# A change to a kernel

A Trainium2 kernel in raw Bass. Each change is traced through the code before it is run; then its result is given, and at the end why.

## The inputs

From the reference program:

~~~python
D_MODEL = 1024
BATCH = 1
SEQ = 256
DEPTH = 2
GLA_HEADS = 4
GLA_DK = 128
GLA_DV = 128
GLA_LOWRANK = 16
GLA_GATE_NORM = 16.0
GLA_CHUNK = 64
MOBA_HEADS = 8
MOBA_HD = 64
MOBA_BLOCK = 256
MOBA_TOPK = 3
MOBA_QCHUNK = 64
ROPE_THETA = 10000.0
MLSTM_HEADS = 4
MLSTM_DQK = 64
MLSTM_DV = 128
MLSTM_CHUNK = 64
MLSTM_CONV = 4
D_FF = 4 * D_MODEL
N_BRANCH = 3
EPS = 1e-6
GLA_K = GLA_HEADS * GLA_DK
GLA_V = GLA_HEADS * GLA_DV
MOBA_W = MOBA_HEADS * MOBA_HD
MLSTM_QK = MLSTM_HEADS * MLSTM_DQK
MLSTM_V = MLSTM_HEADS * MLSTM_DV
IN_SPLITS = (GLA_K, GLA_K, GLA_V, GLA_V, GLA_LOWRANK,
             MOBA_W, MOBA_W, MOBA_W,
             MLSTM_QK, MLSTM_QK, MLSTM_V, MLSTM_V, MLSTM_HEADS, MLSTM_HEADS,
             N_BRANCH * D_MODEL)
D_IN = sum(IN_SPLITS)
DEPTH_2 = 1
N_HEADS = 8
QK_NOPE_DIM = 64
QK_ROPE_DIM = 32
V_HEAD_DIM = 64
Q_LORA_RANK = 256
KV_LORA_RANK = 256
ATTN_WIDTH = N_HEADS * V_HEAD_DIM
Q_BLOCK = 128
FOURIER_GROUPS = 8
FOURIER_GROUP_DIM = 64
N_ADA = 6
def setup_inputs(seed=0):
    out = dict(first_inputs(seed))
    for name, value in second_inputs(seed + 1).items():
        if name != "x":
            out[name + "_2"] = value
    return out
def setup_inputs(seed=0):
    import zlib
    import numpy as np
    out = dict(_drawn_inputs(seed))
    spreads = {}
    factors = {'gla_a_b': 8.0,
     'gla_norm_g': 5.998,
     'moba_qn_g': 8.0,
     'moba_kn_g': 8.0,
     'mlstm_i_b': 8.0,
     'mlstm_norm_g': 6.968,
     'gate_b': 8.0,
     'b_ada_2': 6.652,
     'g_norm_mix_2': 8.0,
     'g_q_lat_2': 8.0,
     'g_kv_lat_2': 8.0,
     'w_uq_2': 8.0,
     'w_uk_2': 8.0,
     'b_gates_2': 8.0,
     'g_norm_ffn_2': 8.0,
     'b_router_group_2': 8.0,
     'b_router_expert_2': 8.0,
     'g_norm_final_2': 7.956,
     'b_ada_final_2': 2.842}
    for name, (base, spread) in spreads.items():
        noise = np.random.default_rng([zlib.crc32(name.encode()), seed]).standard_normal(out[name].shape)
        drawn = base * np.exp(spread * noise) if base else spread * noise
        out[name] = __import__('jax').numpy.asarray(drawn.astype(out[name].dtype))
    for name, factor in factors.items():
        out[name] = (out[name] * factor).astype(out[name].dtype)
    return out
~~~

## The kernel

This version passes the check below. Parts that the changes do not touch are left out, as marked.

~~~python
from contextlib import ExitStack
import numpy as np
import concourse.bass as bass
from concourse import mybir
F32 = mybir.dt.float32
F32R = mybir.dt.float32r
BF16 = mybir.dt.bfloat16
U8 = mybir.dt.uint8
I32 = mybir.dt.int32
ALU = mybir.AluOpType
ACT = mybir.ActivationFunctionType
AX_X = mybir.AxisListType.X
P = 128
T = 256
NT = T // P
D = 1024
KD = D // P
DEPTH = 2
L = 64
NC = T // L
W = 512
EPS = 1e-6
NEG = -1e30
FF_CHUNKS = 4 * D // W
# ... lines 25 to 36 left out
LAYER_UNITS = 16 * 2 + 6 + 4 + 4 * FF_CHUNKS
BLOCK2_UNITS = 12 + 2 + 4 + 4
DENSE_UNITS = DEPTH * LAYER_UNITS + BLOCK2_UNITS
UNITS = DENSE_UNITS + 3 * EXPERTS
DENSE_HALVES, HALVES = 2 * DENSE_UNITS, 2 * UNITS
HID_BASE = 2 * DEPTH * FF_CHUNKS
SORT_BASE = KD // 2 * (2 * DEPTH + 2)
# ... lines 44 to 60 left out
B2_AT, B2_N = offsets(B2_COLS)
CONST_AT, CONST_N = offsets(CONST_COLS)
MOE_AT, MOE_N = offsets(MOE_COLS)
LOW, HIGH, MID, SPARE = (4, 5), (0, 1), (2, 3), (6, 7)
PAIRED = [(4 * (g // 2) + g % 2, 4 * (g // 2) + g % 2 + 2) for g in range(H8 // 2)]
SIGNALS = """
dve act pool
hi lo used
landed0 landed1 landed2 landed3
ld_x ld_const ld_small ld_c ld_gate ld_rows ld_dft ld_ada0 ld_ada1 st_out
ones_set
rows_squared rows_mean rows_rsqrt row0_scaled row1_scaled
norm_turned norm_hi norm_lo
narrow_hi narrow_lo narrow_sum narrow_read narrow_turned
acc0 evac0 evac1 gate_sum gate_done
gla_up gla_abs gla_log gla_cum gla_exp gla_turned gla_scaled gla_kt gla_ke gla_at gla_masked
gla_kv gla_state gla_out gla_copied gla_var gla_rs gla_silu gla_y
rope_sq rope_var rope_scaled rope_done
moba_turned moba_qk
sm_score sm_max sm_exp sm_turned sm_copied sm_weighed sm_out
ml_set ml_turned ml_filled ml_conv ml_abs ml_log ml_w2 ml_iw ml_em ml_exp ml_spread ml_spread_read ml_cols
ml_kturned ml_kw ml_vx ml_kv ml_state ml_q ml_pick ml_gap ml_decay ml_score ml_weighed
ml_out ml_var ml_rs ml_o ml_y
br_turned br_hi br_lo br_prod br_sum
mix_turned mix_hi mix_lo x_sum
ff_relu ff_hid hid_turned hid_hi hid_lo
# ... lines 87 to 93 stand in the diff
ot_turned ot_copied y_hi y_lo
fin_row
""".split()
class Line:
    def __init__(self, e, sems, own):
        self.e, self.sems, self.own = e, sems, own
        self.told, self.passed, self.before = {}, {}, None
        self.half = 0
    def wait_ge(self, sem, value):
        if value > self.passed.get(sem, 0):
            self.e.wait_ge(self.sems[sem], value)
            self.passed[sem] = value
    def in_turn(self):
        if self.before:
            self.wait_ge(*self.before)
    def tell(self, ins, sem=None, chain=True):
        sem = sem or self.own
        ins.then_inc(self.sems[sem], 1)
        self.told[sem] = self.told.get(sem, 0) + 1
        if chain:
            self.before = (sem, self.told[sem])
class Pe(Line):
    def mm(self, out, lhsT, rhs, start=True, stop=True, sem=None):
        ins = self.e.matmul(out, lhsT, rhs, start=start, stop=stop, skip_group_check=True)
        if sem:
            ins.then_inc(self.sems[sem], 1)
    def turn(self, out, in_, ident, sem=None):
        ins = self.e.transpose(out, in_, ident)
        if sem:
            ins.then_inc(self.sems[sem], 1)
class Scalar(Line):
    def act(self, out, in_, func=ACT.Copy, sem=None, chain=True, **kw):
        if chain:
            self.in_turn()
        self.tell(self.e.activation(out, in_, func, **kw), sem, chain)
class Vector(Line):
    def tt(self, out, a, b, op, sem=None, chain=True):
        if chain:
            self.in_turn()
        self.tell(self.e.tensor_tensor(out, a, b, op), sem, chain)
    def ts(self, out, a, s1, s2, op0, op1=None, sem=None):
        self.in_turn()
        if op1 is None:
            self.tell(self.e.tensor_scalar(out, a, s1, None, op0), sem)
        else:
            self.tell(self.e.tensor_scalar(out, a, s1, s2, op0, op1), sem)
    def stt(self, out, a, s, b, op0, op1, sem=None):
        self.in_turn()
        self.tell(self.e.scalar_tensor_tensor(out=out, in0=a, scalar=s, in1=b, op0=op0, op1=op1), sem)
    def copy(self, out, a, sem=None):
        self.in_turn()
        self.tell(self.e.tensor_copy(out, a), sem)
    def reduce(self, out, a, op, sem=None, negate=None):
        self.in_turn()
        self.tell(self.e.tensor_reduce(out, a, AX_X, op, negate=negate), sem)
    def recip(self, out, a, sem=None):
        self.in_turn()
        self.tell(self.e.reciprocal(out, a), sem)
    def fill(self, out, v, sem=None):
        self.in_turn()
        self.tell(self.e.memset(out, v), sem)
    def scan(self, out, a, b, op0, op1, sem=None):
# ... lines 156 to 161 stand in the diff
CHUNKS = (0, 4, 1, 7, 5, 2, 8, 3, 6, 9) + tuple(range(10, 16))
PLACE = {c: n for n, c in enumerate(CHUNKS)}
CHUNK_HALVES = KD // 2
STREAM = CHUNK_HALVES * len(CHUNKS)
TURNS = (4, 5, 0)
def turn_banks(place):
    return tuple(TURNS[(NT * place + t) % 3] for t in range(NT))
def layer_order():
    order, step = [], [0]
    pieces = {n: CHUNK_HALVES for n in range(2)}
    def stream(n=1):
        for _ in range(n):
            if step[0] < STREAM:
                order.append("stream")
                step[0] += 1
                continue
            for b in pieces:
                if pieces[b]:
                    if f"turn{b}" in order:
                        order.append(f"branch{b}")
                        pieces[b] -= 1
                    break
    def made(c):
        return c is None or step[0] > CHUNK_HALVES * (PLACE[c] + 1)
    gla = [None] * 4 + [0] * 2 + [1] * 6 + [2] * 3 + [3] * 4
    mlstm = [7] * 11 + [8] * 4 + [9] * 8
# ... lines 188 to 205 left out
def block2_order():
    order, fill = [], ["stream"] * 16 + ["branch"] * 4
    order += ["stream"] * 4 + ["lat", "kr", "stream", "lat", "krturn", "stream", "stream", "latturn", "stream", "qkv"]
    for n in range(6):
        order += (["rot"] if n < 2 else []) + ["fourier", fill.pop(0)]
    for n in range(15):
        order.append("mla")
        if len(fill) > 1:
            order.append(fill.pop(0))
    return order + ["turn"] + fill + ["last"] * 3 + ["mix01", "last"]
ORDER2 = block2_order()
def build_program(nc, wall, wexp, moe, wada, small, gate_b, rows2, consts, dft, pos, c, x_in, out):
    with ExitStack() as ctx:
        def sb(name, shape, dt=F32):
            return ctx.enter_context(nc.sbuf_tensor(name, shape, dt))
# ... lines 221 to 223 left out
        X = sb("X", [P, NT, D])
# ... lines 225 to 234 left out
        cact = sb("cact", [P, KD])
# ... lines 236 to 238 left out
        g_at, G = nc.sbuf_base, sb("G", [P, NT, 3 * D])
        s_at, S = nc.sbuf_base, sb("S", [P, 5632])
        MS = sb("MS", [P, 2592])
        PS = ctx.enter_context(nc.psum_tensor("PS", [P, 8, W], F32))
        sems = {n: ctx.enter_context(nc.semaphore("s_" + n)) for n in SIGNALS}
        Gf = G[:, :, :].rearrange("p t n -> p (t n)")
        ada_rows = Gf[:, 0:4 * D].rearrange("p (c w) -> p c w", w=W)
# ... lines 246 to 266 left out
        xs = S[:, 0:NT * D].rearrange("p (t d) -> p t d", t=NT)
        mix = PR[:, 0:NT * D].rearrange("p (t d) -> p t d", t=NT)
        relu, hid = chunk(0), chunk(1)
        ada_stage, ada_acc = proj(4, 4), proj(8)[:, 0:W]
# ... lines 271 to 284 left out
        def sm_pt(n, g):
            a = S[:, 0:2 * W] if n < DEPTH else Gf[:, 4096:5120]
# ... lines 287 to 314 left out
        gates2 = PR[:, 0:NT * 2 * D].rearrange("p (t n) -> p t n", t=NT)
# ... lines 316 to 323 left out
        mix2 = PR[:, 6144:6144 + NT * D].rearrange("p (t d) -> p t d", t=NT)
# ... lines 325 to 327 left out
        before = MS[:, 1024 + MOE_AT["before"][0]:1024 + MOE_AT["before"][1]]
# ... lines 329 to 333 left out
        xs_hi = rounded("xs_hi", [P, NT, D], s_at, 2048)
        xs_lo = rounded("xs_lo", [P, NT, D], g_at, 4096)
# ... lines 336 to 343 left out
        def load_unit(e, u):
            e.dma_start(stage[:, u % STAGES, :], wall[u:u + 1, :, :].rearrange("o p n -> p (o n)")).then_inc(
                sems[f"landed{u % STAGES}"], 16)
# ... lines 347 to 415 left out
        def norm_dve(v, n):
            v.wait_ge("rows_squared", 2 * n + 2)
            v.ts(st[:, 2:4], st[:, 0:2], 1.0 / D, EPS, ALU.mult, ALU.add, sem="rows_mean")
# ... lines 419 to 425 left out
        def norm_gain_dve(v, n, i):
            v.wait_ge("rows_squared", 2 * n + 2)
            v.ts(st[:, 2:4], st[:, 0:2], 1.0 / D, EPS, ALU.mult, ALU.add, sem="rows_mean")
# ... lines 429 to 431 left out
            for t in range(NT):
                v.stt(xs[:, t, :], X[:, t, :], st[:, 2 + t:3 + t], gain, ALU.mult, ALU.mult, sem="row1_scaled" if t else "row0_scaled")
# ... lines 434 to 450 left out
        def raw_turn_dve(v, n, i, gain):
            for b in (2 * i, 2 * i + 1):
                v.wait_ge("norm_hi", 4 * n + b + 1)
                for k in (2 * b, 2 * b + 1):
                    v.stt(a_lo[:, k, :], PS[:, (SPARE + MID)[b], (k % 2) * T:(k % 2 + 1) * T], gain[:, k:k + 1],
                          r32(a_hi[:, k, :]), ALU.mult, ALU.subtract, sem="norm_lo" if k % 2 else None)
        def mean_dve(v, n):
            v.wait_ge("rows_squared", 2 * n + 2)
            v.ts(st[:, 2:4], st[:, 0:2], 1.0 / D, EPS, ALU.mult, ALU.add, sem="rows_mean")
        def diagonal_dve(v):
            mean_dve(v, 2 * DEPTH)
            v.wait_ge("rows_rsqrt", 2 * DEPTH + 1)
            for t in range(NT):
                v.ts(diag[:, t, :], ident, row_scale(t), None, ALU.mult, sem="row1_scaled" if t else "row0_scaled")
        def diagonal_pe(p):
            p.wait_ge("rows_added", FF_CHUNKS)
# ... lines 467 to 473 left out
        def diagonal_turn_act(a):
            n, shift = 2 * DEPTH, cond[:, 0:8]
# ... lines 476 to 480 left out
        def diagonal_turn_dve(v):
            n, shift = 2 * DEPTH, cond[:, 0:8]
            for b in range(KD // 2):
                v.wait_ge("norm_hi", 4 * n + b + 1)
                for k in (2 * b, 2 * b + 1):
                    v.stt(a_lo[:, k, :], PS[:, (SPARE + MID)[b], (k % 2) * T:(k % 2 + 1) * T], shift[:, k:k + 1],
# ... lines 487 to 491 left out
        def norm_turn_pe(p, n):
            p.wait_ge("ld_const", 16)
            p.wait_ge("row0_scaled", n - 2 * DEPTH + 1)
            p.wait_ge("row1_scaled", n - 2 * DEPTH + 1)
# ... lines 496 to 510 left out
        def norm_turn_dve(v, n, scale, bias=None):
            for b in range(KD // 2):
                v.wait_ge("norm_hi", 4 * n + b + 1)
                for k in (2 * b, 2 * b + 1):
                    ps = PS[:, b, (k % 2) * T:(k % 2 + 1) * T]
                    if bias is None:
                        v.stt(a_lo[:, k, :], ps, scale[:, k:k + 1], r32(a_hi[:, k, :]), ALU.mult, ALU.subtract,
                              sem="norm_lo" if k % 2 else None)
                    else:
                        v.stt(a_lo[:, k, :], ps, bias[:, k:k + 1], r32(a_hi[:, k, :]), ALU.add, ALU.subtract,
# ... lines 521 to 527 left out
        def narrow_groups(use):
            if use < DEPTH:
                return lay("wsm").rearrange("p (k n) -> p k n", k=KD), ((0, 16, 0), (16, MH, 32), (20, MH, 64)), 64 + MH
            name, n = (("wkr", ROPE2), ("wr", 36))[use - DEPTH]
            return b2(name).rearrange("p (k n) -> p k n", k=KD), ((0, n, 0),), n
        def narrow_weights_act(a, use, later=0):
            src, groups, width = narrow_groups(use)
            hi, lo = narrow_views(width)
            a.wait_ge("ld_small", 16 * (min(use, DEPTH) + 1))
# ... lines 537 to 541 left out
            for x, n, row in groups:
                a.act(hi[:, :, row:row + n], src[:, :, x:x + n], sem="narrow_hi" if x + n in (24, ROPE2, 36) else None)
        def narrow_weights_dve(v, use):
            src, groups, width = narrow_groups(use)
            hi, lo = narrow_views(width)
            v.wait_ge("narrow_hi", use + 1)
            for x, n, row in groups:
                v.tt(lo[:, :, row:row + n], src[:, :, x:x + n], r32(hi[:, :, row:row + n]), ALU.subtract,
                     sem="narrow_lo" if x + n in (24, ROPE2, 36) else None)
        def narrow_pe(p, use, norm):
# ... lines 552 to 557 left out
            if use < DEPTH:
# ... lines 559 to 573 left out
        def narrow_tokens_dve(v, use):
            n = narrow_groups(use)[2]
            v.wait_ge("narrow_sum", use + 1)
            v.copy(MS[0:n, 0:T], PS[0:n, 6, 0:T], sem="narrow_read")
            v.wait_ge("narrow_turned", use - DEPTH + 1)
        def sums0(l, n):
            return (16 + 6 + FF_CHUNKS + 1) * l + n
# ... lines 581 to 610 left out
        def stream_dve(v, l):
            for n in range(16):
                banks = turn_banks(n)
                for half in range(CHUNK_HALVES):
# ... lines 615 to 618 left out
                    elif half == CHUNK_HALVES - 1:
# ... lines 620 to 627 left out
                        v.stt(G[:, 0, cols], PS[:, banks[0], :], row_scale(0), G[:, 1, cols], ALU.mult, ALU.add, sem="gate_sum")
                        v.wait_ge("used", v.half + 1)
                        v.stt(G[:, 1, cols], PS[:, banks[1], :], row_scale(1), G[:, 1, cols], ALU.mult, ALU.add, sem="gate_sum")
# ... lines 631 to 635 left out
        def gla_pe(p, l):
# ... lines 637 to 642 left out
            for src in range(2):
                evac_done(p, l, src)
                for b in range(2):
                    if src == 0:
# ... lines 647 to 649 left out
                    for j in range(2):
                        for t in range(NT):
                            p.turn(PS[:, 6 + b, (2 * j + t) * P:(2 * j + t + 1) * P],
                                   chunk(src)[:, t, (2 * b + j) * P:(2 * b + j + 1) * P], ident,
# ... lines 654 to 719 left out
        def gla_dve(v, l):
# ... lines 721 to 723 left out
            v.stt(gE1, gB, -1.0, gB, ALU.mult, ALU.max, sem="gla_abs")
# ... lines 725 to 727 left out
            v.stt(gB, gB, 0.0, gE1, ALU.min, ALU.subtract)
# ... lines 729 to 734 left out
            for src in range(2):
                v.wait_ge("gla_exp", 2 * l + src + 1)
                for b in range(2):
                    v.wait_ge("gla_turned", 4 * l + 2 * src + b + 1)
                    cols = slice(b * W, (b + 1) * W)
                    ps = PS[:, 6 + b, :]
                    if src == 0:
                        v.stt(gE1[:, cols], ps, float(GD) ** -0.5, gE1[:, cols], ALU.mult, ALU.mult, sem="gla_scaled")
# ... lines 743 to 747 left out
            v.fill(gB, 0.0)
            yield
            for t in range(NT):
                v.wait_ge("gla_at", 2 * l + t + 1)
                v.in_turn()
                v.tell(v.e.copy_predicated(heads(gat[:, t, :], GH), gm8[:, :].unsqueeze(1).broadcast_to([P, GH, P]),
                                           heads(PS[:, 6 + t, :], GH)), "gla_masked")
                yield
            for cix in range(NC - 1):
                v.wait_ge("gla_kv", 3 * l + cix + 1)
                bank = 6 + cix % 2
                if cix == 0:
                    v.copy(gS[0], PS[:, bank, :], sem="gla_state")
                else:
                    for h in range(GH):
                        hc = slice(h * P, (h + 1) * P)
                        v.stt(gS[cix][:, hc], gS[cix - 1][:, hc], gdec[:, h * NC + cix:h * NC + cix + 1], PS[:, bank, hc],
# ... lines 765 to 767 left out
            for t in range(NT):
                v.wait_ge("gla_out", 2 * l + t + 1)
                v.copy(gout, PS[:, 6 + t, :], sem="gla_copied")
# ... lines 771 to 891 left out
        def softmax_dve(v, n, dst, scale, causal, score):
# ... lines 893 to 899 left out
            for t in range(NT):
# ... lines 901 to 904 left out
                for g in range(4):
# ... lines 906 to 909 left out
                    if causal:
                        v.wait_ge("sm_turned", at + g - 1)
                        cm = const("cmask")[:, T - keys:T].unsqueeze(1).broadcast_to([P, 2, keys])
                        v.stt(pv, ps, scale, cm, ALU.mult, ALU.add)
# ... lines 914 to 1059 left out
        def mlstm_dve(v, l):
            yield
            v.wait_ge("ml_filled", 2 * l + 2)
            for g in range(4):
                v.ts(qk[:, g, :], pad[:, g, 0:T], conv[:, g, 0:1], None, ALU.mult)
                for j in range(1, 4):
                    v.stt(qk[:, g, :], pad[:, g, j:j + T], conv[:, g, j:j + 1], qk[:, g, :], ALU.mult, ALU.add,
# ... lines 1067 to 1074 left out
            v.stt(mtmp, b_, -1.0, b_, ALU.mult, ALU.max, sem="ml_abs")
            yield
            v.wait_ge("ml_log", l + 1)
            v.stt(mtmp, b_, 0.0, mtmp, ALU.min, ALU.subtract)
# ... lines 1079 to 1084 left out
            v.fill(st[0:MH, 120:121], 0.0)
            v.copy(bl.unsqueeze(2), c4(b_)[:, :, L - 1:L])
# ... lines 1087 to 1093 left out
            v.copy(iwa[:, T:T + 4], st[0:MH, 132:136], sem="ml_iw")
# ... lines 1095 to 1099 left out
            v.copy(st[:, 144:168], PS[:, MID[0], 0:24])
# ... lines 1101 to 1104 left out
            v.fill(vx[:, :, :, MV:MV + 1], 1.0, sem="ml_set")
# ... lines 1106 to 1109 left out
            for cix in range(NC - 1):
                v.wait_ge("ml_kv", 3 * l + cix + 1)
                bank = MID[cix % 2]
                if cix == 0:
                    v.copy(mS[0].rearrange("p g v -> p (g v)"), PS[:, bank, 0:258], sem="ml_state")
                else:
                    for pr in range(2):
                        v.stt(mS[cix][:, pr, :], mS[cix - 1][:, pr, :], iwb[:, pr, T + cix:T + cix + 1],
                              PS[:, bank, pr * 129:(pr + 1) * 129], ALU.mult, ALU.add, sem="ml_state" if pr else None)
                yield
            for t in range(NT):
                v.wait_ge("ml_pick", 2 * l + t + 1)
                v.tt(dm, ml_cols[:, 0, t, :].unsqueeze(2).broadcast_to([P, MH, P]), heads(PS[:, MID[0], :], MH), ALU.subtract)
                v.stt(dm, dm, 0.0, const("lmask").unsqueeze(1).broadcast_to([P, MH, P]), ALU.min, ALU.add, sem="ml_gap")
# ... lines 1124 to 1133 left out
                v.copy(den.rearrange("p (j b o) -> p j b o", j=2, o=1), o2[:, :, :, MV:MV + 1])
                v.stt(den, den, -1.0, den, ALU.mult, ALU.max)
# ... lines 1136 to 1157 left out
        def turn_rows_pe(p, i, src, banks):
            for b in range(2):
                for j in range(2):
                    for t in range(NT):
                        k = 2 * b + j
                        p.turn(PS[:, banks[b], (2 * j + t) * P:(2 * j + t + 1) * P], src[:, t, k * P:(k + 1) * P], ident,
# ... lines 1164 to 1184 left out
        def branch_dve(v, b, first, acc, gate, gates_done, banks, sums):
            v.wait_ge("gate_done", gates_done)
            for nh in range(2):
# ... lines 1188 to 1190 left out
                gs = [gate[:, t, b * D + nh * W:b * D + (nh + 1) * W] for t in range(NT)]
# ... lines 1192 to 1197 left out
                if not first:
                    for t in range(NT):
                        v.tt(acc[:, t, cols], acc[:, t, cols], gs[t], ALU.add, sem="br_sum" if t else None)
                spent_dve(v)
                yield
        def mix_turn_pe(p, src, half, sums):
            p.wait_ge("br_sum", sums)
            for b in (2 * half, 2 * half + 1):
                for j in range(2):
                    for t in range(NT):
                        k = 2 * b + j
                        p.turn(PS[:, (MID + SPARE)[b], (2 * j + t) * P:(2 * j + t + 1) * P], src[:, t, k * P:(k + 1) * P], ident,
# ... lines 1210 to 1219 left out
        def mix_pe(p, n, src, sums, pairs, last=()):
            for half in range(2):
                for nh in range(2):
                    if nh and not half:
                        mix_turn_pe(p, src, 1, sums)
# ... lines 1225 to 1270 left out
        def down_pe(p, nk, hi, lo, first, final):
            accs = [[PS[:, 2 * t, :], PS[:, 2 * t + 1, :]] for t in range(NT)]
            for k in range(nk):
                half_ready(p)
                if not (final and k == nk - 1):
                    product(p, accs, hi, lo, k, [(0, W), (W, D)], first and k == 0, False, True)
# ... lines 1277 to 1298 left out
                a.wait_ge("hid_turned", 2 * i + b + 1)
                a.act(hi[:, 2 * b:2 * b + 2, :].rearrange("p k t -> p (k t)"), PS[:, SPARE[b], :], sem="hid_hi")
        def hid_turn_dve(v, i):
            hi, lo = hid_cols(i)
            for b in range(2):
                v.wait_ge("hid_hi", 2 * i + b + 1)
                v.tt(lo[:, 2 * b:2 * b + 2, :].rearrange("p k t -> p (k t)"), PS[:, SPARE[b], :],
                     r32(hi[:, 2 * b:2 * b + 2, :].rearrange("p k t -> p (k t)")), ALU.subtract, sem="hid_lo")
        def hid_ready(p, i):
            p.wait_ge("hid_hi", 2 * (i + 1))
            p.wait_ge("hid_lo", 2 * (i + 1))
        def ada_pe(p, j):
            p.wait_ge("ada_sum", j + 1)
            if j < FF_CHUNKS:
                for i in range(4):
                    p.mm(PS[:, 6, i:i + 1], ada_acc[:, i * P:(i + 1) * P], ones[:, 0:1], sem="ada_spread" if i == 3 else None)
            else:
                p.mm(PS[:, 7, :], ones[:, :], ada_acc, sem="ada_spread")
        def ada_act(a, j):
            if j < FF_CHUNKS:
                a.wait_ge("ada_spread", j + 1)
                a.act(ada_cols[:, 4 * j:4 * j + 4], PS[:, 6, 0:4], sem="ada_read")
        def ada_dve(v, j):
            v.wait_ge("act", 1)
            for k in range(KD):
                src = ada_stage[:, k * W:(k + 1) * W]
# ... lines 1325 to 1331 stand in the diff
                if k % 2:
                    yield
        def ada_rows_dve(v, j):
# ... lines 1335 to 1342 stand in the diff
                p.wait_ge("ada_read", min(i, FF_CHUNKS))
                p.wait_ge("rows_added", i - FF_CHUNKS)
                hid_turn_pe(p, i)
            for cl in range(FF_CHUNKS):
                i = FF_CHUNKS * l + cl
                if cl + 1 < FF_CHUNKS:
                    up_pe(p, None, 2 * i + 2, lambda: turn(i))
                hid_ready(p, i)
                if i + 1 == 2 * FF_CHUNKS:
                    p.wait_ge("ff_relu", 2 * i + 2)
                    gain_rows_pe(p, 8, LOW)
                for k, _ in enumerate(down_pe(p, 4, *hid_cols(i), cl == 0, cl == FF_CHUNKS - 1)):
                    if k == 1:
                        ada_pe(p, i)
                    if k == 2 and cl + 2 == FF_CHUNKS:
                        turn(i + 1)
        def ff_act(a, l):
            def hidden(i):
                for t in range(NT):
                    if t == 0:
                        a.wait_ge("acc0", sums0(l, 22 + i - FF_CHUNKS * l + 1))
                    else:
                        a.wait_ge("used", a.half + 1)
                    a.wait_ge("ff_hid", 2 * i)
                    a.wait_ge("rows_rsqrt", 2 * l + 2)
                    a.act(relu[:, t, :], PS[:, (LOW if i % FF_CHUNKS else HIGH)[t], :], ACT.Relu, scale=row_scale(t), sem="ff_relu")
            spent_act(a)
            raw_turn_act(a, 2 * l + 1, 1, lay("g2"))
            a.wait_ge("norm_lo", 8 * l + 8)
            a.in_turn()
# ... lines 1373 to 1380 stand in the diff
            spent_act(a)
            for cl in range(FF_CHUNKS):
                i = FF_CHUNKS * l + cl
                if cl + 1 < FF_CHUNKS:
                    spent_act(a, 2)
                    hid_turn_act(a, i)
                    spent_act(a)
                    hidden(i + 1)
                    spent_act(a)
                spent_act(a, 2)
                ada_act(a, i)
                spent_act(a)
                if cl + 2 == FF_CHUNKS:
                    hid_turn_act(a, i + 1)
                spent_act(a)
                if l + 1 == DEPTH and cl == 3:
                    for k in range(2):
                        a.wait_ge("ang_set", k + 1)
                        a.act(rope2[:, k, :], Gf[:, 5312 + 32 * k:5344 + 32 * k], ACT.Sin, sem="ang_sin")
        def ff_dve(v, l):
            def hidden(i):
                for t in range(NT):
                    v.wait_ge("ff_relu", 2 * i + t + 1)
                    v.wait_ge("hid_turned", 2 * i)
                    v.tt(hid[:, t, :], relu[:, t, :], relu[:, t, :], ALU.mult, sem="ff_hid")
# ... lines 1406 to 1409 left out
            hidden(FF_CHUNKS * l)
            spent_dve(v)
            for cl in range(FF_CHUNKS):
                i = FF_CHUNKS * l + cl
                ada = ada_dve(v, i)
                if cl + 1 < FF_CHUNKS:
# ... lines 1416 to 1420 left out
                        spent_dve(v)
                        next(ada, None)
                else:
                    whole(ada)
                spent_dve(v, 2)
                ada_rows_dve(v, i)
                spent_dve(v)
                if cl + 2 == FF_CHUNKS:
                    hid_turn_dve(v, i + 1)
                if cl + 1 < FF_CHUNKS:
                    spent_dve(v)
                if l + 1 == DEPTH and cl == 1:
                    cond_dve(v)
                if l + 1 == DEPTH and cl == 2:
                    angles_dve(v)
            for n in range(2):
                if n == 0:
                    v.wait_ge("acc0", sums0(l + 1, 0))
                else:
                    v.wait_ge("used", v.half + 1)
                for t in range(NT):
                    cols = slice(n * W, (n + 1) * W)
                    v.tt(X[:, t, cols], PS[:, 2 * t + n, :], X[:, t, cols], ALU.add, sem="x_sum")
                if l + 1 == DEPTH:
                    v.wait_ge("gain_rows", 1)
                    for t in range(NT):
# ... lines 1447 to 1452 stand in the diff
                    g.wait_ge("x_sum", 8 * l + 4)
                g.wait_ge("ada_sum", j)
                for u in range(2):
                    g.e.dma_start(ada_stage[:, u * UNIT:(u + 1) * UNIT],
                                  wada[2 * j + u:2 * j + u + 1, :, :].rearrange("o p n -> p (o n)")).then_inc(
                        sems[f"ld_ada{u}"], 16)
        OPERANDS = ((0, 3, ga_hi, ga_lo, SPARE), (2, 9, h_hi, h_lo, MID), (1, 4, at_hi, at_lo, SPARE))
        MIX_PAIRS = (HIGH, LOW)
        def branch_banks(n):
            return [turn_banks(16 + 2 * n + nh) for nh in range(2)]
        def layer_pe(p, l):
            p.wait_ge("ld_const", 16)
            for i in range(2):
                raw_turn_pe(p, 2 * l, i, (("ada_read", FF_CHUNKS * l), ("x_sum", 8 * l - 2 + 2 * i)) if l else (("ld_x", 16),))
            bank_free = {}
            parts = dict(stream=stream_pe(p, l, bank_free), gla=gla_pe(p, l), moba=moba_pe(p, l), mlstm=mlstm_pe(p, l))
            for n, (_, _, hi, lo, _) in enumerate(OPERANDS):
                def ready(j, n=n):
                    return (("br_hi", 6 * l + 2 * n + j + 1), ("br_lo", 6 * l + 2 * n + j + 1))
                parts[f"branch{n}"] = branch_pe(p, hi, lo, ready, bank_free, branch_banks(n), 6 * l + 2 * n)
            turn_after = ((("gla_y", 2 * l + 2), ("moba_qk", 4 * l + 4)), (("ml_y", 2 * l + 2),), (("sm_out", 2 * l + 2),))
            for name in ORDER:
                if name in parts:
                    next(parts[name], None)
                elif name == "narrow":
                    narrow_pe(p, l, 2 * l)
                elif name.startswith("turn"):
# ... lines 1480 to 1483 left out
                elif name == "mix01":
# ... lines 1485 to 1488 left out
        def layer_act(a, l):
# ... lines 1490 to 1499 left out
            a.e.dma_start(G[:, 1, :], gate_b[l:l + 1, :].broadcast_to([P, 3 * D])).then_inc(sems["ld_gate"], 16)
            narrow_weights_act(a, l)
            parts = dict(stream=stream_act(a, l), gla=gla_act(a, l), moba=moba_act(a, l), mlstm=mlstm_act(a, l))
            for name in ORDER:
                if name in parts:
                    next(parts[name], None)
                elif name.startswith("turn"):
                    n = int(name[4:])
                    turn_rows_act(a, 3 * l + n, OPERANDS[n][2], OPERANDS[n][4])
                elif name.startswith("branch"):
                    spent_act(a)
                elif name == "mix01":
# ... lines 1512 to 1514 left out
        def layer_dve(v, l):
# ... lines 1516 to 1523 left out
            parts = dict(stream=stream_dve(v, l), gla=gla_dve(v, l), rope=rope_dve(v, l), moba=moba_dve(v, l),
                         mlstm=mlstm_dve(v, l))
            for n, (b, _, _, _, _) in enumerate(OPERANDS):
                parts[f"branch{n}"] = branch_dve(v, b, n == 0, mix, G, 12 * l + 12, branch_banks(n), sums0(l, 16 + 2 * n))
            for name in ORDER:
                if name in parts:
                    next(parts[name], None)
                elif name == "narrow":
                    v.wait_ge("narrow_sum", l + 1)
                    scales = MS[0:64 + MH, 0:T]
                    v.copy(scales, PS[0:64 + MH, 7, 0:T])
                    v.tt(fix[0:16, 0:T], PS[0:16, 6, 0:T], scales[0:16, :], ALU.mult)
                    v.tt(lf_row, PS[64:64 + MH, 6, 0:T], scales[64:64 + MH, :], ALU.mult)
                    v.tt(li_row, PS[32:32 + MH, 6, 0:T], scales[32:32 + MH, :], ALU.mult, sem="narrow_read")
                    v.fill(pad[:, :, 0:3], 0.0, sem="ml_set")
                    v.ts(conv[:, 2:4, :], conv[:, 2:4, :], float(MK) ** -0.5, None, ALU.mult)
                elif name.startswith("turn"):
                    n = int(name[4:])
                    turn_rows_dve(v, 3 * l + n, OPERANDS[n][2], OPERANDS[n][3], OPERANDS[n][4])
                elif name == "mix01":
                    mix_turn_dve(v, l, 0)
            mix_dve(v, l, MIX_PAIRS, None, None, [lambda: raw_turn_dve(v, 2 * l + 1, 0, lay("g2"))])
            ff_dve(v, l)
        def layer_pool(g, l):
            norm_pool(g, 2 * l)
            parts = dict(gla=gla_pool(g, l), rope=rope_pool(g, l), mlstm=mlstm_pool(g, l))
            for name in ORDER:
                if name in parts:
                    next(parts[name], None)
            norm_pool(g, 2 * l + 1)
            ff_pool(g, l)
        def gate_cols(i):
            return slice(GATES2[i] * W, (GATES2[i] + 1) * W)
        def stream2_pe(p, bank_free):
            for n in range(6):
                banks = turn_banks(n)
                for half in range(CHUNK_HALVES):
                    norm_ready(p, 2 * DEPTH, 2 * half)
                    project_half(p, banks, 2 * half, KD, free=((), ()) if half else [bank_free.get(b, ()) for b in banks],
                                 tell0=half == CHUNK_HALVES - 1)
                    if half == CHUNK_HALVES - 1:
                        for t, b in enumerate(banks):
                            bank_free[b] = ((f"evac{t}", 20 + n + 1) if n < 2 else ("gate_sum", 24 + 2 * (n - 2) + t + 1),)
                    yield
        def stream2_act(a):
            def gate(i):
                for t in range(NT):
                    a.wait_ge("gate_sum", 24 + 2 * i + t + 1)
                    a.act(gates2[:, t, gate_cols(i)], gates2[:, t, gate_cols(i)], ACT.Sigmoid, sem="gate_done")
            for n in range(6):
                for half in range(CHUNK_HALVES):
                    if half == CHUNK_HALVES - 1 and n < 2:
                        a.wait_ge("acc0", sums0(DEPTH, n + 1))
                        a.act(chunk(4 + n)[:, 0, :], PS[:, turn_banks(n)[0], :], sem="evac0")
                    if half == 1 and n > 2:
                        gate(n - 3)
                    spent_act(a)
                    if half == CHUNK_HALVES - 1 and n == 5:
                        gate(3)
                    yield
        def stream2_dve(v):
            for n in range(6):
                banks = turn_banks(n)
                for half in range(CHUNK_HALVES):
                    if half == CHUNK_HALVES - 1 and n < 2:
                        v.wait_ge("used", v.half + 1)
                        v.copy(chunk(4 + n)[:, 1, :], PS[:, banks[1], :], sem="evac1")
                    elif half == CHUNK_HALVES - 1:
                        cols = gate_cols(n - 2)
                        v.wait_ge("ld_gate", 48)
                        for t in range(NT):
                            if t == 0:
                                v.wait_ge("acc0", sums0(DEPTH, n + 1))
# ... lines 1597 to 1651 left out
        def latents_dve(v):
            gains = lsm[:, B2_AT["gq"][0]:B2_AT["gkv"][1]]
            for b in range(2):
                v.wait_ge("lat_hi", b + 1)
                for k in (2 * b, 2 * b + 1):
                    v.stt(h_lo[:, k, :], PS[:, MID[b], (k % 2) * T:(k % 2 + 1) * T], gains[:, k:k + 1], r32(h_hi[:, k, :]),
# ... lines 1658 to 1669 left out
        def angles_dve(v):
            pf, ang, n, r = (Gf[:, 5120 + 64 * i:5120 + 64 * (i + 1)] for i in range(4))
# ... lines 1672 to 1678 left out
            v.copy(pf[:, 0:NT], posi)
            for t in range(NT):
                v.ts(ang[:, t * 16:(t + 1) * 16], const("invf"), pf[:, t:t + 1], None, ALU.mult)
            for i, (quarter, shift) in enumerate(((0.25, np.pi / 2), (0.0, 0.0))):
# ... lines 1683 to 1686 left out
                v.stt(rr, nn, -c1, a, ALU.mult, ALU.add)
                v.stt(rr, nn, -c2, rr, ALU.mult, ALU.add)
                v.stt(rr, nn, -c3, rr, ALU.mult, ALU.add)
                v.ts(rr, rr, float(shift), lim, ALU.add, ALU.min)
                v.ts(rr, rr, -lim, None, ALU.max, sem="ang_set")
        def cond_dve(v):
            v.wait_ge("ld_small", 16 * (DEPTH + 1))
            v.wait_ge("ada_read", FF_CHUNKS)
# ... lines 1695 to 1724 left out
        def qkv_dve(v):
            for half, banks in enumerate(QKV):
                width, dst, view = qkv_parts(half)
                v.wait_ge("used", v.half + 1)
                v.copy(dst(1), view(PS[:, banks[1], 0:width]), sem="evac1")
                spent_dve(v)
        def mla_pe(p):
            p.wait_ge("mla_rot", 2)
            p.wait_ge("lat_lo", 4)
            for i, src in enumerate((Q, K)):
                for g in range(4):
# ... lines 1736 to 1738 left out
                    for j in range(2):
                        for t in range(NT):
                            h = 2 * g + j
                            p.turn(PS[0:QK2, bank, (2 * j + t) * P:(2 * j + t + 1) * P], src[:, t, h * QK2:(h + 1) * QK2], ident,
# ... lines 1743 to 1746 left out
            yield from softmax_pe(p, DEPTH, lambda h, t: QT[:, h, tok(t)], lambda h, n: KT[:, h, 0:n],
                                  lambda h, t: V[:, t, h * HD:(h + 1) * HD], False, MID)
        def mla_act(a):
# ... lines 1750 to 1755 left out
            yield from softmax_act(a, DEPTH, float(QK2) ** -0.5, False, MID)
        def rotate_dve(v, x, n, cs, sem=None):
            cos, sin = (a.unsqueeze(1).broadcast_to([P, n, 16]) for a in cs)
            w4 = [Gf[:, 5376 + 128 * i:5376 + 128 * i + 16 * n].rearrange("p (n d) -> p n d", n=n) for i in range(4)]
# ... lines 1760 to 1766 left out
        def rotation_dve(v):
            v.wait_ge("ang_sin", 2)
            v.wait_ge("evac0", 26)
            for t in range(NT):
# ... lines 1771 to 1773 left out
                v.copy(heads(K[:, t, :], H8)[:, :, HD:QK2], kr[:, t:t + 1, :].broadcast_to([P, H8, 32]), sem="mla_rot")
                yield
        def mla_dve(v):
            v.wait_ge("fou_feat", 2)
            for i, dst in enumerate((QT, KT)):
                for g in (0, 2):
                    v.wait_ge("mla_turned", 4 * i + g + 1)
                    v.copy(dst[:, 2 * g:2 * g + 2, :], PS[0:QK2, (MID + SPARE)[g], :].rearrange("p (h t) -> p h t", h=2),
                           sem="mla_t0")
                yield
            yield from softmax_dve(v, DEPTH, lambda t: chunk(4)[:, t, :], float(QK2) ** -0.5, False, MID)
# ... lines 1785 to 1790 left out
        def first_max(v, x, n, best, onehot, sem=None):
# ... lines 1792 to 1800 left out
        def order_dve(v):
# ... lines 1802 to 1805 left out
            v.stt(key, PS[:, 7, 256:260], 4.0, const("desc")[:, 0:4], ALU.mult, ALU.add)
            v.copy(rank[:, 0, :], PS[:, 7, 264:268])
            v.copy(rank[:, 1, :], PS[:, 7, 272:276])
# ... lines 1809 to 1813 left out
            v.copy(order_at, cnt[0:1, :], sem="order_set")
            v.ts(base, pos, 0.0, float(P), ALU.is_gt, ALU.mult)
            v.stt(base, pos, float(P), base, ALU.mult, ALU.add)
# ... lines 1817 to 1821 left out
        def weights_dve(v):
# ... lines 1823 to 1831 left out
            for t in range(NT):
                v.stt(sel[:, t, :], oh1[:, t, :], NEG, sel[:, t, :], ALU.mult, ALU.add)
# ... lines 1834 to 1880 left out
        def sort_first_dve(v, b):
            v.wait_ge("norm_hi", SORT_BASE + b + 1)
            for k in (2 * b, 2 * b + 1):
                v.stt(a_lo[:, k, :], PS[:, b, (k % 2) * T:(k % 2 + 1) * T], cond[:, 16 + k:17 + k], r32(a_hi[:, k, :]),
# ... lines 1885 to 1889 left out
        def sort_rest_dve(v, k):
            v.wait_ge("norm_hi", SORT_BASE + 5 + k)
            v.stt(sorted_rest[:, :, 1, k, :], PS[:, 7, 0:3 * P].rearrange("p (x s) -> p x s", x=3),
# ... lines 1893 to 1928 left out
        def expert_down_pe(p, i):
# ... lines 1930 to 1936 left out
            for k in range(2):
                half_ready(p)
                expert_product(p, tiles, accs, k, [(0, W), (W, D)], i % PER_GROUP == 0 and k == 0,
# ... lines 1940 to 1947 left out
        def experts_pe(p):
# ... lines 1949 to 1956 left out
            for i in range(EXPERTS):
# ... lines 1958 to 1960 left out
                elif i < KD + TILES:
# ... lines 1962 to 1976 left out
        def experts_act(a):
# ... lines 1978 to 1985 left out
            a.e.dma_start(PR[:, 8192:8192 + D], rows2[0:1, 4 * D:5 * D].broadcast_to([P, D])).then_inc(sems["ld_rows"], 16)
# ... lines 1987 to 1995 left out
            for i in range(EXPERTS):
# ... lines 1997 to 2001 left out
                elif i < KD + TILES:
# ... lines 2003 to 2013 left out
        def experts_dve(v):
            def hidden(i):
                for t, x in enumerate(group_of(i)):
                    v.wait_ge("ex_silu", hidden_before(i) + t + 1)
                    v.wait_ge("hid_turned", HID_BASE + i)
                    v.stt(eh[:, t, :], sg[:, t, :], cws[:, x, i % PER_GROUP:i % PER_GROUP + 1], PS[:, up_bank(i, t), F:2 * F],
# ... lines 2020 to 2033 left out
            v.copy(cws, PS[:, 7, 256:256 + 8 * TILES].rearrange("p (x e) -> p x e", x=TILES), sem="cw_read")
# ... lines 2035 to 2053 left out
            for t in range(NT):
                for n in range(2):
                    cols = slice(n * W, (n + 1) * W)
                    v.wait_ge("gat_done", 4 + KD + 2 * t + n + 1)
                    v.tt(MS[:, 0:W], PS[:, 4 + 2 * t + n, :], ada_rows[:, 2 + n, :], ALU.mult)
# ... lines 2059 to 2061 left out
        def block2_pe(p):
            diagonal_pe(p)
            bank_free = {}
            parts = dict(stream=stream2_pe(p, bank_free), fourier=fourier_pe(p), mla=mla_pe(p),
                         branch=branch_pe(p, h_hi, h_lo, lambda j: (("lat_hi", 3 + j), ("lat_lo", 3 + j)), bank_free,
                                          last_banks(0), 6 * DEPTH),
                         last=branch_pe(p, at_hi, at_lo, lambda j: (("br_hi", 13 + j), ("br_lo", 13 + j)), bank_free,
                                        last_banks(1), 6 * DEPTH + 2))
            for name in ORDER2:
                if name in parts:
                    next(parts[name], None)
                elif name == "kr":
                    narrow_pe(p, 2, 2 * DEPTH)
                elif name == "krturn":
                    narrow_turn_pe(p, 2)
                elif name == "latturn":
                    latents_pe(p)
                elif name == "qkv":
                    qkv_pe(p)
                elif name == "turn":
                    p.wait_ge("sm_out", 6)
                    turn_rows_pe(p, 6, chunk(4), MID)
                elif name == "mix01":
# ... lines 2085 to 2089 left out
        def block2_act(a):
            a.e.dma_start(gates2[:, 1, :], rows2[0:1, 5 * D:7 * D].broadcast_to([P, 2 * D])).then_inc(sems["ld_gate"], 16)
            norm_act(a, 4, "x_sum", (15, 16), False, MS[:, 0:1024].unsqueeze(1).broadcast_to([P, NT, D]))
            a.e.dma_start(dftc, dft).then_inc(sems["ld_dft"], 16)
            a.e.dma_start(MS[:, 1024:1024 + MOE_N], moe).then_inc(sems["ld_dft"], 16)
# ... lines 2095 to 2097 left out
            for name in ORDER2:
                if name in parts:
                    next(parts[name], None)
                elif name == "latturn":
                    latents_act(a)
                elif name == "qkv":
                    qkv_act(a)
                elif name == "turn":
                    turn_rows_act(a, 6, at_hi, MID)
                elif name in ("branch", "last"):
                    spent_act(a)
                elif name == "mix01":
# ... lines 2110 to 2115 left out
            for t in range(NT):
                a.wait_ge("fin_row", t + 1)
                a.e.dma_start(out[t * P:(t + 1) * P, :], xs[:, t, :]).then_inc(sems["st_out"], 16)
        def block2_dve(v):
# ... lines 2120 to 2122 left out
            parts = dict(stream=stream2_dve(v), lat=latent_norm_dve(v), fourier=fourier_dve(v), rot=rotation_dve(v),
                         mla=mla_dve(v),
                         branch=branch_dve(v, 1, True, mix2, gates2, 28, last_banks(0), sums0(DEPTH, 6)),
                         last=branch_dve(v, 0, False, mix2, gates2, 32, last_banks(1), sums0(DEPTH, 8)))
            for name in ORDER2:
                if name in parts:
                    next(parts[name], None)
                elif name == "kr":
                    v.wait_ge("narrow_sum", 3)
                    v.copy(MS[0:ROPE2, 0:T], PS[0:ROPE2, 6, 0:T], sem="narrow_read")
                elif name == "krturn":
                    v.wait_ge("narrow_turned", 1)
                    v.copy(kr, narrow_out(2), sem="rope_kr")
                elif name == "latturn":
                    latents_dve(v)
                elif name == "qkv":
                    qkv_dve(v)
                elif name == "turn":
                    turn_rows_dve(v, 6, at_hi, at_lo, MID)
                elif name == "mix01":
                    mix_turn_dve(v, 2, 0)
            mix_dve(v, 2, MIX_PAIRS, ada_rows[:, 0:2, :], narrow_weights_dve)
# ... lines 2145 to 2148 left out
            gain = PR[:, 8192:8192 + D]
            scf, shf = (ada_rows[:, i:i + 2, :].rearrange("p c w -> p (c w)") for i in (6, 4))
            v.ts(scf, scf, 1.0, None, ALU.add)
            v.wait_ge("ld_rows", 32)
# ... lines 2153 to 2166 left out
        def _(e):
            sp = Line(e, sems, None)
            sp.wait_ge("ld_x", 16)
            for u in range(DENSE_UNITS):
# ... lines 2171 to 2173 left out
                e.dma_start(stage[:, u % STAGES, :], wall[u:u + 1, :, :].rearrange("o p n -> p (o n)")).then_inc(
                    sems[f"landed{u % STAGES}"], 16)
# ... lines 2176 to 2178 left out
            for u, (i, part) in enumerate(EXPERT_PARTS, DENSE_UNITS):
# ... lines 2180 to 2182 left out
                e.dma_start(stage[:, u % STAGES, :], wexp[bass.ds(groups[i // PER_GROUP], 1), n:n + 1, :, :].rearrange(
                    "g o p n -> p (g o n)")).then_inc(sems[f"landed{u % STAGES}"], 16)
            sp.wait_ge("st_out", 16 * NT)
        @block.scalar
        def _(e):
            a = Scalar(e, sems, "act")
            e.dma_start(X[:, :, :], x_in.rearrange("(t p) d -> p t d", p=P)).then_inc(sems["ld_x"], 16)
            e.dma_start(csm[:, :], consts).then_inc(sems["ld_const"], 16)
            e.dma_start(lsm[:, :], small[0:1, :, :].rearrange("o p n -> p (o n)")).then_inc(sems["ld_small"], 16)
            e.dma_start(cact[:, :], c).then_inc(sems["ld_c"], 16)
            a.wait_ge("ld_c", 16)
            a.act(cact[:, :], cact[:, :], ACT.Silu)
            for l in range(DEPTH):
# ... lines 2196 to 2198 left out
        def _(e):
            v = Vector(e, sems, "dve")
            v.fill(ones[:, :], 1.0)
            v.fill(mhalf[:, :], -0.5, sem="ones_set")
            v.wait_ge("ld_const", 16)
            v.ts(gm8[:, :], const("lmask"), 0.0, None, ALU.is_equal)
            for l in range(DEPTH):
# ... lines 2206 to 2208 left out
        def _(e):
            g = Gp(e, sems, "pool")
            for l in range(DEPTH):
# ... lines 2212 to 2214 left out
        def _(e):
            p = Pe(e, sems, None)
            for l in range(DEPTH):
# ... lines 2218 to 2258 left out
def _mix(w):
    a, b = _chunk(w[:, 0:W]), _chunk(w[:, W:D])
    return [a[0:1], b[0:1], a[1:2], b[1:2]]
def _layout(i):
# ... lines 2263 to 2265 left out
    for l in range(DEPTH):
# ... lines 2267 to 2271 left out
        for c in range(FF_CHUNKS):
            if c + 1 < FF_CHUNKS:
# ... lines 2274 to 2296 left out
    for l in range(DEPTH):
# ... lines 2298 to 2307 left out
    six = [b_ada[k * D:(k + 1) * D] for k in range(6)]
    parts = dict(gmix=_cols(i["g_norm_mix_2"][0]), gffn=_cols(i["g_norm_ffn_2"][0]), gq=_cols(i["g_q_lat_2"][0]),
# ... lines 2310 to 2312 left out
                 wr=_narrow(np.concatenate([i["w_router_group_2"][0], i["w_router_expert_2"][0].reshape(D, 32)], 1)),
# ... lines 2314 to 2317 left out
    rows2 = np.concatenate([six[2], six[5], bf[:D], bf[D:], i["g_norm_final_2"], i["b_gates_2"][0]])[None]
    wa, wf = i["w_ada_2"][0], i["w_ada_final_2"]
    order = [wa[:, k * D:(k + 1) * D] for k in (0, 1, 3, 4, 2, 5)] + [wf[:, :D], wf[:, D:]]
    wada = np.concatenate([_chunk(w[:, n:n + W]) for w in order for n in (0, W)], 0)
    consts, dft = _constants()
    return dict(wall=wall, wexp=wexp, moe=moe, wada=wada, small=np.stack(layers), gate_b=i["gate_b"],
                rows2=rows2, consts=consts, dft=dft,
                pos=i["positions_2"].reshape(NT, P).T, c=_cols(i["c_2"].reshape(-1)), x_in=i["x"][0])
def kernel(**inputs):
# ... lines 2327 to 2333 left out
    out = nc.dram_tensor("out", (T, D), F32, kind="ExternalOutput").ap()
    build_program(nc, out=out, **args)
    result = run_bass_kernel_spmd(nc, [arrays], core_ids=[0])
    return result.results[0]["out"].reshape(1, T, D)
~~~

## The check

Each version is built for the chip and then run in the instruction-level simulator with its race detector on. The run must end, and the outputs must be finite and agree with the reference within bounds. A version can fail by a data race, a semaphore race, a deadlock, NaN or inf, wrong values, a read of memory that it has not written, or a refusal by the build. The simulator fills memory that was never written with NaN and refuses most reads of bytes that still belong to an earlier tile. The race detector takes semaphore waits and drains, with what follows from them, as order. Queue order serves between TensorE's matmuls and transposes, except in the row-tile case below; on another engine it does not order a compute instruction's write after an earlier compute instruction's read, whatever the distance. It also counts as data races, when nothing orders them, two engines on one PSUM bank and 32-partition quadrant, reads included; two matmuls from different row tiles of one tiling mode into one bank and quadrant; and two Pool instructions in which different Q7 cores both read or both write the same 16 partitions, the cores being counted from each operand's start partition. A wait on an engine's compute instruction covers its earlier compute instructions. Most reads of SBUF or PSUM bytes last written under another tensor's name are refused, padding included.

## Change 1, to the kernel above

~~~diff
--- before.py
+++ after.py
@@ -87,7 +87,7 @@
 ada_sum ada_spread ada_read
 cond_set rope_kr fou_seq fou_read fou_feat
 lat_var lat_rs lat_normed ang_set ang_sin lat_turned lat_hi lat_lo mla_rot mla_turned mla_t0 mla_t1
-rows_added
+rows_zeroed rows_added
 route_sub route_exp
 ex_silu ex_hid
 gain_rows grp_onehot grp_counted order_set vs_hi vs_lo slot_set gat_done cw_set cw_sum cw_read
@@ -156,6 +156,9 @@
         self.in_turn()
         self.tell(self.e.tensor_tensor_scan(out, a, b, 0.0, op0, op1), sem)
 class Gp(Line):
+    def fill(self, out, v, sem=None):
+        self.in_turn()
+        self.tell(self.e.memset(out, v), sem)
     def tt(self, out, a, b, op, sem=None):
         self.in_turn()
         self.tell(self.e.tensor_tensor(out, a, b, op), sem)
@@ -1325,7 +1328,10 @@
                 if k == 0:
                     v.wait_ge("ada_spread", j)
                 v.wait_ge(f"ld_ada{k // 4}", 16 * (j + 1))
-                if k == 0:
+                if k == 0 and j >= FF_CHUNKS:
+                    v.wait_ge("ld_rows", 16)
+                    v.stt(ada_acc, src, cact[:, 0:1], ada_rows[:, j - FF_CHUNKS, :], ALU.mult, ALU.add)
+                elif k == 0:
                     v.ts(ada_acc, src, cact[:, 0:1], None, ALU.mult)
                 else:
                     v.stt(ada_acc, src, cact[:, k:k + 1], ada_acc, ALU.mult, ALU.add, sem="ada_sum" if k == KD - 1 else None)
@@ -1335,8 +1341,7 @@
             if j >= FF_CHUNKS:
                 row = ada_rows[:, j - FF_CHUNKS, :]
                 v.wait_ge("ada_spread", j + 1)
-                v.wait_ge("ld_rows", 16)
-                v.tt(row, PS[:, 7, :], row, ALU.add, sem="rows_added")
+                v.copy(row, PS[:, 7, :], sem="rows_added")
         def ff_pe(p, l):
             up_pe(p, 2 * l + 1, 0)
             def turn(i):
@@ -1373,8 +1378,8 @@
             a.e.dma_start(lsm[:, :], small[l + 1:l + 2, :, :].rearrange("o p n -> p (o n)")).then_inc(sems["ld_small"], 16)
             if l + 1 == DEPTH:
                 a.e.dma_start(posi, pos).then_inc(sems["ld_c"], 16)
-                a.wait_ge("br_sum", 4 * DEPTH)
-                a.e.dma_start(Gf[:, 0:4 * D], rows2[0:1, 0:4 * D].broadcast_to([P, 4 * D])).then_inc(sems["ld_rows"], 16)
+                a.wait_ge("rows_zeroed", 1)
+                a.e.dma_start(Gf[0:1, 0:4 * D], rows2[0:1, 0:4 * D]).then_inc(sems["ld_rows"], 16)
             norm_act(a, 2 * l + 1, "x_sum", (8 * l + 3, 8 * l + 4), False)
             spent_act(a, 2)
             hidden(FF_CHUNKS * l)
@@ -1447,6 +1452,9 @@
                         v.tt(xs[:, t, n * W:(n + 1) * W], X[:, t, n * W:(n + 1) * W], PS[:, LOW[n], :], ALU.mult)
             spent_dve(v)
         def ff_pool(g, l):
+            if l + 1 == DEPTH:
+                g.wait_ge("br_sum", 4 * DEPTH)
+                g.fill(Gf[:, 0:4 * D], 0.0, sem="rows_zeroed")
             for cl in range(FF_CHUNKS):
                 j = FF_CHUNKS * l + cl
                 if cl == 0:
~~~

### Trace

1. The diff, hunk by hunk.
 - SIGNALS gains the semaphore `rows_zeroed`.
 - `Gp` gains `fill`: a Pool memset that tells the named semaphore.
 - `ada_dve`: for j >= FF_CHUNKS, k = 0 becomes a `stt` adding `ada_rows[:, j - FF_CHUNKS, :]`, behind `ld_rows` 16.
 - `ada_rows_dve`: the add of PSUM bank 7 to the row becomes a copy, and its `ld_rows` wait goes.
 - `ff_act`: for l = 1 the wait on `br_sum` 8 becomes a wait on `rows_zeroed` 1, and the DMA into `Gf[:, 0:4096]` becomes a DMA into partition 0 only.
 - `ff_pool`: for l = 1, a wait on `br_sum` 8 and a fill of `Gf[:, 0:4096]` come first.

2. Arithmetic. FF_CHUNKS = 4*1024//512 = 8, so j runs 0..7 in layer 0 and 8..15 in layer 1. `ada_rows` is 4096 columns in rows of 512, so it has 8 rows; j = 8 takes row 0, j = 11 row 3 and j = 15 row 7. Partition 0 holds the bias and partitions 1..127 hold zero. `p.mm(PS[:, 7, :], ones[:, :], ada_acc, ...)` sums over all 128 partitions and gives every output partition that sum, so the bias enters exactly once. The copy then writes bias plus product. Values agree with the former broadcast add up to fp32 rounding.

3. Does the copy overwrite the row before the `stt` has read it? The `stt` at k = 0 is chained by `in_turn`; the last k tells `ada_sum` j+1; `ada_pe` waits on that and tells `ada_spread` j+1; `ada_rows_dve` has `v.wait_ge("ada_spread", j + 1)`. The read is therefore ordered before the write. For j = 8 the counts are `ada_sum` 9 and `ada_spread` 9. Closed.

4. Does `ld_rows` 16 also cover the zeros of partitions 1..127? The fill tells `rows_zeroed`, ACT waits for 1 before it issues the DMA, and the DMA adds 16 to `ld_rows`. A DVE wait on 16 follows from the fill as well as from the DMA. The Trainium skill's DMA page says that the full 16 means all data landed, and this is the first load on `ld_rows` in the printed lines. The later one (`PR[:, 8192:...]`) is waited for with 32. Closed.

5. Legality of the new operands. The memset is on GpSimd over SBUF, fp32, partitions 0..127, one contiguous run of 4096 elements; no PSUM is touched, and the skill lists memset among GpSimd's operations. The new `stt` takes two SBUF tensor inputs, both from partition 0, so no quadrant mismatch arises. `ada_rows` and `Gf` are views of G, so the name is unchanged between fill, DMA and read. Closed.

6. Is the fill safe against the gate reads of layer 1? `branch_dve` tells `br_sum` once per half for the two non-first branches: 2 x 2 = 4 per layer, 8 after layer 1. The eighth increment comes from the last gate add on DVE, and DVE waited on `gate_done` before the branches. So the fill starts after the last printed gate access. Closed for a race.

7. Where does the fill stand on Pool, and where does the wait stand on ACT? `layer_pool` ends with

 `norm_pool(g, 2 * l + 1)`
 `ff_pool(g, l)`

 With l = 1 Pool runs `norm_pool(g, 3)` first and only then the fill in `ff_pool`. On ACT, `ff_act` has

 `a.wait_ge("rows_zeroed", 1)`
 `a.e.dma_start(Gf[0:1, 0:4 * D], ...)`
 `norm_act(a, 2 * l + 1, "x_sum", (8 * l + 3, 8 * l + 4), False)`

 so `norm_act` of n = 3 stands behind the wait for the fill. Question: does `norm_pool` of n = 3 need `norm_act` of n = 3?

8. The chain of the norm. `norm_dve` and `mean_dve` print `v.wait_ge("rows_squared", 2 * n + 2)` and then tell `rows_mean`. With n = 3 the wait is for 8. Two increments per norm give 2 after n = 0, 4 after n = 1 and 6 after n = 2; the last two belong to n = 3, whose squares are taken on ACT after `x_sum` reaches 11 and 12, by the `norm_act` call above. So DVE stays at 6 of 8 until ACT passes `rows_zeroed`.

9. What `norm_pool` waits for is in left-out lines. Its role is fixed by the printed ones: `rows_rsqrt` is waited for by ACT (`a.wait_ge("rows_rsqrt", 2 * l + 2)`) and by DVE (`diagonal_dve`); DVE prepares mean plus EPS under `rows_mean` and fills `mhalf` with -0.5 as an exponent; `norm_pool` is Pool's per-norm step, called with the same n. A step that takes the reciprocal root of the mean of norm 3 has to wait for `rows_mean` 4, since it would otherwise read a statistic not yet made. `rows_mean` 4 needs `rows_squared` 8.

10. The cycle, with numbers, at l = 1:
 - ACT stops at `rows_zeroed` >= 1, value 0.
 - Pool, in `norm_pool(g, 3)`, stops at `rows_mean` >= 4, value 3.
 - DVE stops at `rows_squared` >= 8, value 6.
 - The two missing increments are behind ACT's stopped wait.
 Each queue is in order, so nothing steps past. No other printed line tells `rows_zeroed`.

11. Was it so before the change? ACT then waited on `br_sum` 8, told by DVE in the branches, ahead of the mix and of norm 3. That wait did not involve Pool's step of norm 3, so there was no cycle. In layer 0 the new lines are skipped, and n = 1 runs freely. The stop is met first in layer 1.

12. Remaining places. PE's wait `rows_added`, i - FF_CHUNKS, still counts one per j through the copy. Bank 7 keeps its former reader and writer. The wait `ada_spread` >= j before the first write of `ada_acc` is unchanged. None of these fails before the stop.

13. Weighing. Arithmetic, operand legality and the data ordering close. The one fault is the position of the fill: behind Pool's norm 3 step, while ACT's squares for that norm stand behind the fill. It depends on no timing, so it occurs on every schedule. One unseen link is the wait inside `norm_pool`, and the data it consumes makes that wait necessary. The forecast is a hang in layer 1, with ACT, Pool and DVE waiting on one another.

Verdict before the run: it deadlocks (chance of passing: 4 in 100).

### Result

The version deadlocked.

~~~text
DeadlockException: Deadlock detected!
simulate(): machine quiescent with 29 timeline(s) still parked — deadlock:
  core 0 I-12340: parked on SemWait { wait: SyncWait { sync_type: semaphore, id: 209, ant_name: Some("s_ff_relu"), wait_mode: sem_ge_imm, wait_value: Some(17), wait_reg: None }, receive_overhead_ns: 29 }
  core 0 I-2620: parked on SemWait { wait: SyncWait { sync_type: semaphore, id: 234, ant_name: Some("s_rows_zeroed"), wait_mode: sem_ge_imm, wait_value: Some(1), wait_reg: None }, receive_overhead_ns: 4 }
  core 0 I-424: parked on SemWait { wait: SyncWait { sync_type: semaphore, id: 103, ant_name: Some("s_hi"), wait_mode: sem_ge_imm, wait_value: Some(238), wait_reg: None }, receive_overhead_ns: 0 }
  core 0 I-5929: parked on SemWait { wait: SyncWait { sync_type: semaphore, id: 121, ant_name: Some("s_rows_squared"), wait_mode: sem_ge_imm, wait_value: Some(8), wait_reg: None }, receive_overhead_ns: 11 }
  core 0 I-7913: parked on SemWai
~~~

## Trying a fix

Steps 7 and 10 found it: I-2620 is ACT at `rows_zeroed` 1. I-5929 at `rows_squared` 8 is DVE's, and I-12340 at `ff_relu` 17 is TensorE's. ACT must square before waiting. The message is cut.

~~~diff
--- before.py
+++ after.py
@@ -1379,7 +1379,8 @@
             if l + 1 == DEPTH:
                 a.e.dma_start(posi, pos).then_inc(sems["ld_c"], 16)
+            norm_act(a, 2 * l + 1, "x_sum", (8 * l + 3, 8 * l + 4), False)
+            if l + 1 == DEPTH:
                 a.wait_ge("rows_zeroed", 1)
                 a.e.dma_start(Gf[0:1, 0:4 * D], rows2[0:1, 0:4 * D]).then_inc(sems["ld_rows"], 16)
-            norm_act(a, 2 * l + 1, "x_sum", (8 * l + 3, 8 * l + 4), False)
             spent_act(a, 2)
             hidden(FF_CHUNKS * l)
~~~

ACT now issues the squares of norm 3 before it waits for the fill, so Pool can leave `norm_pool` and run it. The fill stays behind norm 3, no earlier than before, and `ld_rows` keeps its counts of 16 and 32. No new cycle shows: DVE needs `ld_rows` only at j = 8, after `ff_relu`. What remains is a fault hidden by the stop, such as a left-out use of `Gf`; that looks unlikely. Chance of passing: 88 in 100.

The patched version passed the check.

The run confirms the patch cures the fault; it did not run on a chip. "ACT must square before waiting" is too strong: the fill ahead of `norm_pool` also breaks the cycle. That I-5929 is DVE's fits the print: each printed `rows_squared` wait is DVE's. "only at j = 8" holds for 16; DVE later waits for `ld_rows` 32.

## Why change 1 failed

The deciding rule is in the code: each queue meets its waits in program order, so a wait may not stand ahead of work that the awaited instruction needs. Before the change ACT's wait was for a count that DVE told in the branches, ahead of norm 3, and Pool's step of norm 3 had no part in it. A chip would hang too; the Trainium skill's hang guide lists an unsatisfiable set of semaphore waits as a usual cause.

The trace in hindsight. Step 7 decided it, with ACT's wait in step 10. Steps 8 and 10 hold DVE at `rows_squared` 8, and step 13 puts DVE into the cycle. That fits the message: I-5929 waits for `rows_squared` 8, and each printed wait on it is DVE's. The wait of I-12340 for `ff_relu` 17 is TensorE's, behind the stop, and Pool likely waits for the `rows_mean` 4 of steps 9 and 10. Step 8 also rested on a guess that the squares are made inside `norm_act`; the patched version, which only moves that call ahead of ACT's wait and DMA and passes, bears it out. Step 9 rested on left-out lines of `norm_pool`: the pass shows that the order was the fault, but not which semaphore Pool waited for. The values "value 3" and "value 6" in step 10 are not printed either. The patched version keeps the arithmetic, the operands and the `ld_rows` order of steps 2 to 5.

To carry over. When a change makes one engine wait for an instruction on another engine, list that instruction and what stands ahead of it on its own queue, and check that none of it needs, directly or through a further engine, work queued behind the new wait.
